# A change to a kernel

A Trainium2 kernel in raw Bass. Each change is traced through the code before it is run; then its result is given, and at the end why.

## The inputs

From the reference program:

~~~python
D_MODEL = 1024
BATCH = 1
SEQ = 512
DEPTH = 1
MIX_WIDTH = D_MODEL
SSM_WIDTH = MIX_WIDTH // 2
SSM_GROUP = 16
SSM_GROUPS = SSM_WIDTH // SSM_GROUP
SSM_STATE = 64
ATTN_WIDTH = MIX_WIDTH - SSM_WIDTH
HEAD_DIM = 64
N_Q_HEADS = ATTN_WIDTH // HEAD_DIM
N_KV_HEADS = 2
Q_PER_KV = N_Q_HEADS // N_KV_HEADS
KV_WIDTH = N_KV_HEADS * HEAD_DIM
IN_WIDTH = SSM_WIDTH + ATTN_WIDTH + 2 * KV_WIDTH
WINDOW = 128
BLOCK = 128
ROPE_DIM = HEAD_DIM // 4
ROPE_THETA = 500000.0
D_FF = -(-8 * D_MODEL // (3 * 256)) * 256
NORM_EPS = 1e-6
DT_MIN = 1e-3
DT_MAX = 1e-1
MASK_VALUE = -1e30
DEPTH_2 = 2
N_MIXERS = 2
N_ATTN_LAYERS = (DEPTH_2 + 1) // 2
N_HGRN_LAYERS = DEPTH_2 // 2
ATTN_HEAD_DIM = 64
ATTN_HEADS = D_MODEL // ATTN_HEAD_DIM
DILATED_PATTERNS = ((128, 1), (512, 4), (2048, 16))
N_GROUPS = len(DILATED_PATTERNS)
ROPE_THETA_2 = 10000.0
HGRN_EXPAND = 128
HGRN_HEADS = D_MODEL // HGRN_EXPAND
HGRN_DK = HGRN_EXPAND
HGRN_DV = D_MODEL // HGRN_HEADS
HGRN_CHUNK = 64
def setup_inputs(seed=0):
    out = dict(first_inputs(seed))
    for name, value in second_inputs(seed + 1).items():
        if name != "x":
            out[name + "_2"] = value
    return out
def setup_inputs(seed=0):
    import zlib
    import numpy as np
    out = dict(_drawn_inputs(seed))
    spreads = {}
    factors = {'ssm_lambda_re': 200.0,
     'b_glu': 5.164,
     'attn_sinks': 7.005,
     'hgrn_norm_g_2': 67.866,
     'lb_logits_2': 8.0,
     'ssm_lambda_im': 35.104,
     'ssm_log_dt': 40.856,
     'ssm_b_re': 48.376,
     'ssm_b_im': 48.768,
     'ssm_c_re': 48.768,
     'ssm_c_im': 48.928}
    for name, (base, spread) in spreads.items():
        noise = np.random.default_rng([zlib.crc32(name.encode()), seed]).standard_normal(out[name].shape)
        drawn = base * np.exp(spread * noise) if base else spread * noise
        out[name] = __import__('jax').numpy.asarray(drawn.astype(out[name].dtype))
    for name, factor in factors.items():
        out[name] = (out[name] * factor).astype(out[name].dtype)
    return out
~~~

## The kernel

This version passes the check below. Parts that the changes do not touch are left out, as marked.

~~~python
from contextlib import ExitStack
import numpy as np
import concourse.bass as bass
from concourse import mybir
P = 128
T = 512
D = 1024
DC = D // P
TB = T // P
CLASSES = 4
assert CLASSES == TB
HALF = 512
# ... lines 13 to 20 left out
HEAD_PAIRS = 8
# ... lines 22 to 43 left out
        self.before = before
# ... lines 45 to 49 left out
def plan():
# ... lines 51 to 53 left out
    rows += [("attn_in", 5 * HEAD_PAIRS, 8, [2, 2, 2, 2, 1] * 2), ("attn_out", 4, 8, [2, 2])]
# ... lines 55 to 72 left out
def build(nc, w, x_in, gains_in, lam_in, sink_in, bc_in, c_in, pos_in, iota_in, const_in, freq_in, mask_in, rope2_in,
# ... lines 74 to 82 left out
    XH_AT = WL_AT + 16 * KB
    XL_AT = XH_AT + 16 * KB
    H_AT = XL_AT + 16 * KB
    Y_AT = H_AT + 16 * KB
# ... lines 87 to 100 left out
    x_hi = at("x_hi", XH_AT, [DC, T], f32r)
    x_lo = at("x_lo", XL_AT, [DC, T], f32r)
# ... lines 103 to 139 left out
    o2 = at("o2", Y_AT, [HEAD_PAIRS, T])
# ... lines 141 to 227 left out
    XB = counts([("w_in", 8), ("w_glu", 4), ("w_out", 8), ("gate_up", 8), ("attn_in", 8), ("attn_out", 8),
# ... lines 229 to 339 left out
    OUT_PAIRED = ("attn_out", "hgrn_out")
# ... lines 341 to 369 left out
        after = [s for s in STAGES.values() if s.before is st] if c == len(st.body) - 1 else []
# ... lines 371 to 391 left out
    with nc.Block() as block:
        @block.sync
        def _(sp):
# ... lines 395 to 398 left out
            for name, st in STAGES.items():
# ... lines 400 to 417 left out
                if name == "attn_out":
# ... lines 419 to 427 left out
        def _(pool):
# ... lines 429 to 443 left out
            def send(pa, old):
                pool.wait_ge(p2_ready, TB * pa + TB)
                if not (isinstance(pa, int) and pa == 0):
                    pool.wait_ge(weights_ready, pa)
                pool.sem_inc(sums_sent, 1)
                for b in range(TB):
                    pool.dma_start(far_stat[:, b, :, :], class_stat[32 * b:32 * b + 32, old, :, :, :]).then_inc(far_ready, 16)
# ... lines 451 to 457 left out
        def _(pe):
            def slab(st, c, i, xs=None):
                slot, per = (st.slab0 + c) % 2, st.cum[-1]
                pe.wait_ge(wlo_ready, st.slab0 + c + 1 + len(st.body) * i)
                hi, lo = xs or (x_hi, x_lo)
# ... lines 463 to 485 left out
            def first_slab(st, xs, ready, before, beside=None, chunks=None):
# ... lines 487 to 489 left out
                hi, lo = xs or (x_hi, x_lo)
# ... lines 491 to 504 left out
            def first_pair(st, ready, before, beside=None):
                pe.wait_ge(whi_ready, st.slab0 + 1)
                for c, k in PAIR_ORDER:
# ... lines 508 to 512 left out
                    for m in range(2):
# ... lines 514 to 516 left out
                        pe.matmul(o, w_hi[:, slot, a:a + P], x_hi[:, k, :], start=k == 0, stop=False, skip_group_check=True)
                    if k == 0:
                        pe.wait_ge(wlo_ready, st.slab0 + c + 1)
                    for m in range(2):
                        o, a = ps[:, four_banks(st, 2 * c + m), :], (m * DC + k) * P
                        pe.matmul(o, w_lo[:, slot, a:a + P], x_hi[:, k, :], start=False, stop=False, skip_group_check=True)
                    if c == 0:
                        pe.wait_ge(ready, before + k + 1)
                    for m in range(2):
                        o, a = ps[:, four_banks(st, 2 * c + m), :], (m * DC + k) * P
                        last = pe.matmul(o, w_hi[:, slot, a:a + P], x_lo[:, k, :], start=False, stop=k == DC - 1,
# ... lines 528 to 532 left out
            def out_chunk(st, xs, c, k):
                slot = (st.slab0 + c) % 2
                pe.wait_ge(xlo_ready, XB[st.name] + k + 1)
                if k == 0:
                    pe.wait_ge(wlo_ready, st.slab0 + c + 1)
                hi, lo = xs
                for m in range(2):
                    if (c, k) == (0, 0):
                        pe.wait_ge(tile_free[st.reader], st.free0 + m - 1)
                    o, a = ps[:, bank_of(st, 2 * c + m), :], (m * DC + k) * P
                    pe.matmul(o, w_lo[:, slot, a:a + P], hi[:, k, :], start=k == 0, stop=False)
                    pe.matmul(o, w_hi[:, slot, a:a + P], lo[:, k, :], start=False, stop=False)
                    last = pe.matmul(o, w_hi[:, slot, a:a + P], hi[:, k, :], start=False, stop=k == DC - 1)
                    if k == DC - 1:
                        last.then_inc(tile_done, 1)
# ... lines 548 to 625 left out
            def w_in_slab(c):
                slot = (st.slab0 + c) % 2
                pe.wait_ge(wlo_ready, st.slab0 + c + 1)
                for m in range(2):
# ... lines 630 to 633 left out
                    for k in range(st.kc):
# ... lines 635 to 639 left out
                        pe.matmul(o, w_lo[:, slot, a:a + P], x_hi[:, k, :], start=k == 0, stop=False)
                        pe.matmul(o, w_hi[:, slot, a:a + P], x_lo[:, k, :], start=False, stop=False)
                        last = pe.matmul(o, w_hi[:, slot, a:a + P], x_hi[:, k, :], start=False, stop=k == st.kc - 1)
# ... lines 643 to 727 left out
            def glu_part(s):
                for unit in range(GLU_FROM[s], GLU_FROM[s + 1]):
# ... lines 730 to 740 left out
                    pe.matmul(o, w_lo[:, slot, a:a + P], x_hi[:, k, :], start=k == 0, stop=False)
                    pe.matmul(o, w_hi[:, slot, a:a + P], x_lo[:, k, :], start=False, stop=False)
                    last = pe.matmul(o, w_hi[:, slot, a:a + P], x_hi[:, k, :], start=False, stop=k == 3)
# ... lines 744 to 784 left out
                if c == 0:
                    row_sum("pre_ffn", k)
                elif k == 4:
                    turn_row(1)
                elif k == 6:
                    spread_rstd("pre_ffn")
            for n in range(2):
                if n == 0:
                    dense("gate_up0", "gate_up", beside=beside_pair)
                else:
                    dense("gate_up1")
                dense(f"down{n}", None, (hid_hi, hid_lo), HB[str(n)])
            acc_sum("post_ffn")
            st = STAGES["attn_in"]
            def scores2(pa, old, b):
                near = NEAR2[b]
                if b == 0:
                    pe.wait_ge(rot_ready, 6 * pa + 6)
                for hh in range(2):
                    rows = slice(64 * hh, 64 * hh + 64)
                    pe.matmul(ps[:, 2 + hh, 0:near * P], qkv[rows, old, 0, b * P:(b + 1) * P],
                              qkv[rows, old, 1, (b + 1 - near) * P:(b + 1) * P], start=True, stop=True)
                for g in range(1, GROUPS):
                    for hh in range(2):
                        rows = slice(64 * hh, 64 * hh + 64)
                        last = pe.matmul(ps[:, 2 + hh, (1 + g) * P:(2 + g) * P], qkv[rows, old, 3 * g, b * P:(b + 1) * P],
                                         qkv[rows, old, 3 * g + 1, b * P:(b + 1) * P], start=True, stop=True)
                last.then_inc(s2_done, 1)
            def turn2(pa, b):
                pe.wait_ge(p2_ready, TB * pa + b + 1)
                if not (isinstance(pa, int) and pa == 0 and b == 0):
                    pe.wait_ge(p2t_ready, 2 * TB * pa + 2 * b)
                for hh in range(2):
                    for a in range(NEAR2[b] + 2):
                        last = pe.transpose(ps[:, 5 + hh, a * P:(a + 1) * P], p2[:, hh, a * P:(a + 1) * P], ident)
                    last.then_inc(p2t_done, 1)
            def values2(pa, old, b):
                near = NEAR2[b]
                if b == 0:
                    pe.wait_ge(vtok_ready, 3 * pa + 3)
                pe.wait_ge(p2t_ready, 2 * TB * pa + 2 * b + 2)
                if not (isinstance(pa, int) and pa == 0 and b == 0):
                    pe.wait_ge(o2_ready, TB * pa + b)
                for a in range(near):
                    for hh in range(2):
                        value = slice(64 * hh, 64 * hh + 64)
                        pe.matmul(ps[value, 4, 0:P], v_tok[:, old, 0, b + 1 - near + a, value],
                                  p2_t[:, hh, a * P:(a + 1) * P], start=a == 0, stop=a == near - 1)
                for g in range(1, GROUPS):
                    a = near + g - 1
                    for hh in range(2):
                        value = slice(64 * hh, 64 * hh + 64)
                        last = pe.matmul(ps[value, 4, P:2 * P], v_tok[:, old, g, b, value],
                                         p2_t[:, hh, a * P:(a + 1) * P], start=g == 1, stop=g == GROUPS - 1)
                last.then_inc(o2_done, 1)
            def turn_value(p, sub, t):
                pe.wait_ge(tile_free["act"], st.free0 + PAIR_TILES * p + t + 1)
                if not (isinstance(p, int) and p == 0 and t == 2):
                    pe.wait_ge(vtok_ready, 3 * p + t // 3)
                if joins(p) and t == 2:
                    pe.wait_ge(near_scaled, p - 1)
                if joins(p) and t == 5:
                    pe.wait_ge(joined, p - 1)
                for b in range(TB):
                    last = pe.transpose(ps[:, 7, b * P:(b + 1) * P], qkv[:, sub, t, b * P:(b + 1) * P], ident)
                last.then_inc(vt2_done, 1)
            def spread_weights(bank, n):
                for b in range(TB):
                    last = pe.transpose(ps[:, bank, b * P:(b + 1) * P], wide[n][:, b * P:(b + 1) * P], ident)
                return last
            def attention(p, sub, i, project, attend):
                old, pa = 1 - sub, p - 1
                for j in range(10):
# ... lines 858 to 864 stand in the diff
                        if j == 1:
                            turn_value(pa, old, 8)
                        if joins(p) and j == 3:
                            pe.wait_ge(vtok_ready, 3 * p)
                            pe.wait_ge(weights_ready, pa)
                            spread_weights(7, 0).then_inc(near_spread, 1)
                        if joins(p) and j == 5:
                            if project:
                                pe.wait_ge(vtok_ready, 3 * p + 1)
                            else:
                                pe.wait_ge(near_scaled, pa)
                            spread_weights(7, 1).then_inc(far_spread, 1)
                    if project and j in (4, 7) and not first(p):
                        turn_value(p, sub, j - 2)
                    if project and j <= 8 and not (first(p) and j < 4):
                        project_tile(p, sub, i, j)
                    elif first(p) and j == 0:
# ... lines 882 to 892 stand in the diff
                if m == 0:
                    pe.wait_ge(wlo_ready, st.slab0 + 5 * p + j // 2 + 1)
                pe.wait_ge(tile_free["act"], st.free0 + 9 * p + j - (3 if first(p) else 1))
                o = ps[:, pair_bank(st, p, sub, j), :]
                for k in range(DC):
                    a = (m * DC + k) * P
                    pe.matmul(o, w_lo[:, slot, a:a + P], x_hi[:, k, :], start=k == 0, stop=False)
                    pe.matmul(o, w_hi[:, slot, a:a + P], x_lo[:, k, :], start=False, stop=False)
                    last = pe.matmul(o, w_hi[:, slot, a:a + P], x_hi[:, k, :], start=False, stop=k == DC - 1)
                last.then_inc(tile_done, 1)
            read_out(st.before, st)
            attention(0, 0, 0, True, False)
            attention(1, 1, 0, True, True)
            with pe.Fori(0, HEAD_PAIRS // 2 - 1) as i:
                attention(2 * i + 2, 0, i + 1, True, True)
                attention(2 * i + 3, 1, i + 1, True, True)
            attention(HEAD_PAIRS, 0, 0, False, True)
            for k in range(3):
                out_chunk(STAGES["attn_out"], (x_hi, x_lo), 1, k)
            pe.wait_ge(joined, HEAD_PAIRS - 1)
            pe.wait_ge(weights_ready, HEAD_PAIRS)
            spread_weights(7, 0).then_inc(near_spread, 1)
            spread_weights(5, 1).then_inc(far_spread, 1)
            for k in range(3, DC - 1):
                out_chunk(STAGES["attn_out"], (x_hi, x_lo), 1, k)
            for c in range(2):
                out_chunk(STAGES["attn_out"], (x_hi, x_lo), c, DC - 1)
            def dense_normed(name, part, layer, xs=None, hid=None, operand=None, begun=0):
                st, mean, var = STAGES[name], f"mean_{part}_{layer}", f"var_{part}_{layer}"
                out, nth = YB[f"out_{part}_{layer}"], MEANS[mean]
                paired = name in OUT_PAIRED
                if not paired and (operand or hid is not None):
                    first_slab(st, xs, hid_ready if hid is not None else xlo_ready,
                               hid if hid is not None else XB[operand], None, range(begun, st.kc))
                hi, lo = xs or (x_hi, x_lo)
                shift_point = (4, 2) if paired else shift_at(st)
                for t in range(4 if paired else st.body[0], DC):
                    c, m = divmod(t, st.body[0])
                    slot = (st.slab0 + c) % 2
                    if paired and t == 4:
                        pe.wait_ge(half_lo, OUT_PAIRED.index(name) + 1)
                    elif m == 0 or paired and t == 5:
                        pe.wait_ge(wlo_ready, st.slab0 + c + 1)
                    if t < 2:
                        bank_read(st, t)
                    else:
                        pe.wait_ge(tile_free[st.reader], st.free0 + t - (3 if paired else 1))
                    o = ps[:, bank_of(st, t), :]
                    for k in range(st.kc):
                        if (t, k) == shift_point:
                            pe.wait_ge(root_ready, SK[mean])
                            pe.wait_ge(y_ready, out + 1)
                            pe.matmul(ps[:, SUM, :], ones, y[:, 0, :], start=True, stop=True).then_inc(acc_summed, 1)
                        if (t, k) == fold_at(st):
                            pe.wait_ge(root_ready, SK[mean] + 1)
                            pe.wait_ge(folded, nth + 1)
                            token_sum(MEAN, acc, True, False)
                            token_sum(SUM, acc_sq, True, False)
                        a = (m * st.kc + k) * P
                        pe.matmul(o, w_lo[:, slot, a:a + P], hi[:, k, :], start=k == 0, stop=False, skip_group_check=True)
                        pe.matmul(o, w_hi[:, slot, a:a + P], lo[:, k, :], start=False, stop=False, skip_group_check=True)
                        last = pe.matmul(o, w_hi[:, slot, a:a + P], hi[:, k, :], start=False, stop=k == st.kc - 1,
                                         skip_group_check=True)
                    last.then_inc(tile_done, 1)
                pe.wait_ge(y_ready, out + DC)
                token_sum(MEAN, y[:, DC - 1, :], False, True).then_inc(mean_ready, 1)
                j = SB[var] + DC - 1
                pe.wait_ge(sq_ready, j + 1)
                token_sum(SUM, sq[:, j % 2, :], False, True).then_inc(sq_used, 1)
                pe.wait_ge(mean4_ready, nth + 1)
                spread(SPREAD_MEAN, mean4).then_inc(mean_spread, 1)
                spread_rstd(var)
            def norm_and_ffn(layer, proj, up, down):
# ... lines 966 to 970 left out
            norm_and_ffn("a", "attn_out", "up_a", "down_a")
            st = STAGES["hgrn_in"]
            O_BANK = SUM
            def hgrn_tile(hd, par, j, chunks):
# ... lines 975 to 980 left out
                for k in chunks:
                    a = (m * DC + k) * P
                    pe.matmul(o, w_lo[:, slot, a:a + P], x_hi[:, k, :], start=k == 0, stop=False)
                    pe.matmul(o, w_hi[:, slot, a:a + P], x_lo[:, k, :], start=False, stop=False)
                    last = pe.matmul(o, w_hi[:, slot, a:a + P], x_hi[:, k, :], start=False, stop=k == DC - 1)
                if DC - 1 in chunks:
                    last.then_inc(tile_done, 1)
            def step(hd, par, project, attend):
                a, old = hd - 1, 1 - par
                o_bank = O_BANK if project else O_LAST
                if project:
# ... lines 992 to 994 left out
                if attend:
# ... lines 996 to 998 left out
                    for b in range(TB):
                        sl = slice(b * P, (b + 1) * P)
                        last = pe.matmul(ps[:, 2, sl], k_dec[:, old, sl], q_dec[:, old, sl], start=True, stop=True)
                    last.then_inc(a_done, 1)
                    pe.wait_ge(tile_free["act"], st.free0 + 3 * a + 3)
                    for n, src in enumerate((k_dec, hg_v)):
                        for b in range(TB):
                            sl = slice(b * P, (b + 1) * P)
                            last = pe.transpose(ps[:, 3 + n, sl], src[:, old, sl], ident)
                    last.then_inc(ht_done, 1)
                if project:
# ... lines 1010 to 1012 left out
                if attend:
# ... lines 1014 to 1021 left out
                    if not project:
# ... lines 1023 to 1030 left out
                if project:
                    hgrn_tile(hd, par, 2, range(DC - 1 if attend else DC))
                if attend:
                    pe.wait_ge(st_ready, a + 1)
                    for c in range(1, 8):
                        sl = slice(c * CHUNK, (c + 1) * CHUNK)
                        last = pe.matmul(ps[:, o_bank, sl], state[:, c, :], q_dec[:, old, sl], start=False, stop=c == 7,
                                         skip_group_check=True)
                    last.then_inc(oh_done, 1)
                    if project:
# ... lines 1041 to 1045 left out
            def out_part(c, chunks):
                for k in chunks:
                    out_chunk(STAGES["hgrn_out"], (xo_hi, xo_lo), c, k)
            def first_triple():
                pe.wait_ge(whi_ready, st.slab0 + 1)
                for c, k in TRIPLE_ORDER:
# ... lines 1052 to 1056 left out
                    for j in js:
# ... lines 1058 to 1060 left out
                        pe.matmul(o, w_hi[:, slot, a:a + P], x_hi[:, k, :], start=k == 0, stop=False, skip_group_check=True)
                    if k == 0:
                        pe.wait_ge(wlo_ready, st.slab0 + c + 1)
                    for j in js:
                        o, a = ps[:, four_banks(st, j), :], (j % 2 * DC + k) * P
                        pe.matmul(o, w_lo[:, slot, a:a + P], x_hi[:, k, :], start=False, stop=False, skip_group_check=True)
                    if c == 0:
                        pe.wait_ge(xlo_ready, XB["hgrn_in"] + k + 1)
                    for j in js:
                        o, a = ps[:, four_banks(st, j), :], (j % 2 * DC + k) * P
                        last = pe.matmul(o, w_hi[:, slot, a:a + P], x_lo[:, k, :], start=False, stop=k == DC - 1,
# ... lines 1072 to 1088 left out
        def _(act):
# ... lines 1090 to 1106 left out
            def part_hi(event, c, src, scale=1.0):
                act.activation(chunk(x_hi, c), src, ACT.Copy, scale=scale).then_inc(xhi_ready, 1)
# ... lines 1109 to 1236 left out
                    for c in range(2):
                        body(st, c, 0)
                    with act.Fori(1, st.trips) as i:
                        trip(i, False)
                else:
                    run(act, st, trip)
            rest("w_out")
            act.wait_ge(y_ready, YB["w_out"] + DC)
            square("post_mix", 0, y[:, DC - 1, :])
            take_root("post_mix", 1, D)
            split_hi(STAGES["gate_up0"], 0, 0)
            for c in range(DC):
                act.wait_ge(y_ready, YB["res_mix"] + c + 1)
                part_hi("gate_up", c, h[:, c, :], gain("g_pre_ffn", c))
                square("pre_ffn", c, h[:, c, :])
            act.wait_ge(sq_used, SB["pre_ffn"] + DC)
            act.activation(root[0:1, :], ps[0:1, SUM, :], ACT.Copy).then_inc(row_ready, 1)
            split_hi(STAGES["gate_up0"], 1, 0)
            act.wait_ge(row_turned, 1)
            act.activation(root4, ps[:, ROW, 0:TB], ACT.Sqrt, bias=eps[:, 0:1], scale=1.0 / D).then_inc(root_ready, 1)
            for n in range(2):
                def gated(st, c, i, n=n):
                    k = c + 2 * i
                    act.wait_ge(gate_scaled, HB[str(n)] + k + 1)
                    act.activation(tmp[:, 2, :], tmp[:, 0, :], ACT.Silu).then_inc(silu_ready, 1)
                    act.wait_ge(hid_pre, HB[str(n)] + k + 1)
                    if n:
                        act.wait_ge(tile_done, st.tile0)
                    act.activation(chunk(hid_hi, k), tmp[:, 3, :], ACT.Copy).then_inc(hid_half, 1)
                rest(f"gate_up{n}", gated)
                rest(f"down{n}")
            act.wait_ge(y_ready, YB["ffn"] + DC)
            square("post_ffn", 0, y[:, DC - 1, :])
            take_root("post_ffn", 1, D)
            st = STAGES["attn_in"]
            split_hi(st, 0, 0)
            for c in range(DC):
                act.wait_ge(y_ready, YB["res_ffn"] + c + 1)
                part_hi("attn_in", c, h[:, c, :])
                if c < 4:
                    act.dma_start((rope_c, rope_s, rope_cc, rope_sc)[c][:, :], rope2_in[:, c]).then_inc(rope2_ready, 16)
            def attention(p, sub, i, project, attend):
                old, pa = 1 - sub, p - 1
                for j in range(10):
                    if first(p) and j == 0:
                        split_hi(st, 1, 0)
                    if project and j <= 8 and j % 2 == 0 and not (first(p) and j <= 2):
                        c = 5 * sub + j // 2
                        n0 = st.slab0 + c + 1
                        act.wait_ge(raw_ready[n0 % 2], 16 * (n0 // 2 + 1 + 5 * i))
                        act.wait_ge(tile_done, st.tile0 + 9 * p + j)
                        act.activation(w_hi[:, n0 % 2, :], raw[:, n0 % 2, :], ACT.Copy).then_inc(whi_ready, 1)
                    if attend and j == 1:
                        value_out(pa, old, 8)
                    if project and j in (4, 7):
                        value_out(p, sub, j - 2)
                    if not project and j == 0:
                        split_hi(STAGES["attn_out"], 0, 0)
                    if attend and j in (1, 3, 5, 7):
                        b = j // 2
                        near = NEAR2[b]
                        act.wait_ge(max2_ready, TB * pa + b + 1)
                        for hh in range(2):
                            act.activation(p2[:, hh, 0:near * P], ps[:, 2 + hh, 0:near * P], ACT.Exp,
                                           bias=near_max[:, old, hh, b:b + 1], scale=0.125,
                                           accum_out=near_sum[:, old, hh, b:b + 1])
                            last = act.activation(p2[:, hh, near * P:(near + 2) * P], ps[:, 2 + hh, 2 * P:4 * P], ACT.Exp,
                                                  bias=class_stat[:, old, b, hh, 0:1], scale=0.125,
                                                  accum_out=class_stat[:, old, b, hh, 1:2])
                        last.then_inc(p2_ready, 1)
                    if attend and joins(p) and j == 1:
                        mix_weights(pa)
                    if not project and j == 7:
                        act.wait_ge(p2_ready, TB * HEAD_PAIRS)
# ... lines 1311 to 1318 stand in the diff
                        if j >= 3:
                            bank, tile = to_classes(bank), in_classes(tile)
                        last = act.activation(tile, bank, ACT.Copy)
                        if j % 3 != 2:
                            n = 2 * (j // 3) + j % 3
                            if not (isinstance(p, int) and p == 0 and n < 2):
                                act.wait_ge(rot_ready, 6 * p + n - 1)
                            turned = in_classes(swapped[:, n % 2, :]) if j >= 3 else swapped[:, n % 2, :]
                            for a in range(4):
                                to, at_ = 32 * a, 32 * (a ^ 1)
                                last = act.activation(turned[to:to + 32], bank[at_:at_ + 32], ACT.Copy)
                        last.then_inc(tile_free["act"], 1)
                if not project:
                    mix_weights(HEAD_PAIRS)
            def value_out(p, sub, t):
                act.wait_ge(vt2_done, 3 * p + t // 3 + 1)
                act.activation(v_tok[:, sub, t // 3, :, :].rearrange("p a c -> p (a c)"), ps[:, 7, :],
                               ACT.Copy).then_inc(vtok_ready, 1)
            def mix_weights(nth):
                act.wait_ge(mix_half, nth)
                both = mix[:, 1:3, :].rearrange("p a b -> p (a b)")
                act.activation(both, both, ACT.Exp).then_inc(mix_exp, 1)
            def output_hi(c):
                act.wait_ge(joined, c + 1)
                part_hi("attn_out", c, o2[:, c, :])
            attention(0, 0, 0, True, False)
            attention(1, 1, 0, True, True)
            with act.Fori(0, HEAD_PAIRS // 2 - 1) as i:
                attention(2 * i + 2, 0, i + 1, True, True)
                attention(2 * i + 3, 1, i + 1, True, True)
            attention(HEAD_PAIRS, 0, 0, False, True)
            output_hi(DC - 1)
            def hidden(key):
                def body(st, c, i):
                    for m in range(2):
                        t = 2 * c + m
                        k = t + 4 * i
                        act.wait_ge(tile_done, st.tile0 + t + 4 * i + 1)
                        act.wait_ge(hid_ready, HB[key] + k - 1)
                        act.activation(tmp[:, t % 2, :], ps[:, bank_of(st, t), :], ACT.Relu).then_inc(tile_free["act"], 1)
                        act.drain()
                        act.activation(chunk(hid_hi, k), tmp[:, t % 2, :], ACT.Square).then_inc(hid_half, 1)
                return body
            def flat_trips(st, body):
                paired = st.name in OUT_PAIRED
                if paired:
                    slot = st.slab0 % 2
                    act.wait_ge(raw_ready[slot], 16 * (st.slab0 // 2 + 2))
                    act.wait_ge(tile_done, st.tile0 + st.cum[1])
                    for half, done in enumerate((half_hi, whi_ready)):
                        cols = slice(SLAB // 2 * half, SLAB // 2 * half + SLAB // 2)
                        act.activation(w_hi[:, slot, cols], raw[:, slot, cols], ACT.Copy).then_inc(done, 1)
                    split_hi(st, 0, 1)
                for i in range(st.trips):
                    for c in range(len(st.body)):
                        begun = paired and (i, c) != (1, 1)
                        if not (st is LAST and i == st.trips - 1 and c == len(st.body) - 1) and not begun:
                            split_hi(st, c, i)
                        body(c, i)
            def normed_out(name, layer, part):
                st, var, out = STAGES[name], f"var_{part}_{layer}", YB[f"out_{part}_{layer}"]
                nth = MEANS[f"mean_{part}_{layer}"]
                shift, _ = shift_at(st)
                def body(c, i):
                    for m in range(st.body[c]):
                        t = st.cum[c] + m + st.cum[-1] * i
                        if t == shift:
                            act.wait_ge(acc_summed, nth + 1)
                            act.activation(root[:, :], ps[:, SUM, :], ACT.Copy, scale=1.0 / P).then_inc(root_ready, 1)
                        if t >= shift:
                            for d in range(shift + 1) if t == shift else (t,):
                                act.wait_ge(y_ready, out + max(d, shift) + 1)
                                square(var, d, y[:, d, :])
                flat_trips(st, body)
                act.wait_ge(var4_ready, nth + 1)
                act.activation(root4, var4, ACT.Sqrt, bias=eps[:, 1:2], scale=1.0).then_inc(root_ready, 1)
            def normed(layer, part, n, after):
                for c in range(DC):
# ... lines 1397 to 1400 left out
                    if after:
                        act.activation(x_hi[:, c, :], y[:, c, :], ACT.Identity, scale=g, bias=b).then_inc(xhi_ready, 1)
# ... lines 1403 to 1428 left out
            norm_and_ffn("a", "attn_out", "up_a", "down_a", 0, "hgrn_in")
            st = STAGES["hgrn_in"]
            def step(hd, par, i, project, attend):
                a = hd - 1
                banks = [ps[:, four_banks(st, j) if first(hd) else (st.tile0 + 3 * par + j) % 2, :] for j in range(3)]
                if project:
# ... lines 1435 to 1444 left out
                if project and not (isinstance(hd, int) and hd < 2):
                    head_hi(hd - 2)
                if project:
# ... lines 1448 to 1452 left out
                if attend:
                    act.wait_ge(oh_done, a + 1)
                    act.activation(sq[:, 0, :], ps[:, SUM if project else O_LAST, :], ACT.Square).then_inc(sq_ready, 1)
                if project:
# ... lines 1457 to 1477 left out
        def _(dve):
# ... lines 1479 to 1500 left out
            def part_lo(event, c, src):
                dve.wait_ge(xhi_ready, XB[event] + c + 1)
                tt(chunk(x_lo, c), src, chunk(x_hi, c).bitcast(f32), ALU.subtract).then_inc(xlo_ready, 1)
            def part_lo_gain(event, c, src, scale):
                dve.wait_ge(xhi_ready, XB[event] + c + 1)
                stt(x_lo[:, c, :], src, scale, x_hi[:, c, :].bitcast(f32), ALU.mult, ALU.subtract).then_inc(xlo_ready, 1)
# ... lines 1507 to 1785 left out
            part_lo("w_glu", 0, tmp[:, 2, :])
            part_lo("w_glu", 1, tmp[:, 3, :])
            ssm_chunk(2)
            rotate_q1(1)
            part_lo("w_glu", 2, tmp[:, 2, :])
# ... lines 1791 to 1825 left out
            part_lo("w_glu", 3, tmp[:, 3, :])
# ... lines 1827 to 1849 left out
            part_lo("w_out", 0, y[:, 0, :])
            part_lo("w_out", 1, y[:, 1, :])
# ... lines 1852 to 1859 left out
            for c in range(2, 4):
                part_lo("w_out", c, y[:, c, :])
# ... lines 1862 to 1918 left out
            def attn_lo(c):
                part_lo("attn_in", c, h[:, c, :])
# ... lines 1921 to 1949 left out
            far_sum = far_stat[:, :, :, 1].rearrange("p b h -> p h b")
            lows, mixed, totals = (mix[:, n, :].rearrange("p (h b) -> p h b", h=2) for n in (0, 2, 4))
            def weights_begin(pair, sub):
                if isinstance(pair, int) and pair == HEAD_PAIRS - 1:
                    for arrived in last_far:
                        dve.wait_ge(arrived, 8 * TB)
                else:
                    dve.wait_ge(far_ready, 64 * pair + 64)
                tt(lows, near_max[:, sub], far_max, ALU.min)
                settle()
                tt(mix[:, 1, :], mix[:, 0, :], flat_heads(near_max[:, sub]), ALU.subtract)
                tt(mixed, lows, far_max, ALU.subtract).then_inc(mix_half, 1)
            def weights_end(pair, sub):
                dve.wait_ge(mix_exp, pair + 1)
                tt(mix[:, 3, :], mix[:, 1, :], flat_heads(near_sum[:, sub]), ALU.mult)
                tt(totals, mixed, far_sum, ALU.mult)
                settle()
                tt(mix[:, 3, :], mix[:, 3, :], mix[:, 4, :], ALU.add)
                settle()
                dve.reciprocal(mix[:, 4, :], mix[:, 3, :])
                settle()
                for n in range(2):
                    part, inverse = (mix[:, k, :].rearrange("p (h b) -> p h b", h=2).unsqueeze(3).to_broadcast([P, 2, TB, 64])
                                     for k in (1 + n, 4))
                    last = tt(wide[n].rearrange("p (b h d) -> p h b d", b=TB, h=2), part, inverse, ALU.mult)
                last.then_inc(weights_ready, 1)
            def scale_near(pair, sub):
                dve.wait_ge(near_spread, pair + 1)
                tt(o_near[:, sub, :], o_near[:, sub, :], ps[:, 7, :], ALU.mult).then_inc(near_scaled, 1)
            def add_far(pair, sub, bank):
                dve.wait_ge(far_spread, pair + 1)
                tt(o_far[:, sub, :], o_far[:, sub, :], ps[:, bank, :], ALU.mult)
                settle()
                tt(chunk(o2, pair), o_near[:, sub, :], o_far[:, sub, :], ALU.add).then_inc(joined, 1)
            def attention(p, sub, i, project, attend):
                old, pa = 1 - sub, p - 1
                for j in range(10):
                    if attend and j in (2, 4, 6, 8):
                        b = j // 2 - 1
                        width = (NEAR2[b] + 2) * P
                        for hh in range(2):
                            dve.wait_ge(p2t_done, 2 * TB * pa + 2 * b + hh + 1)
                            dve.tensor_copy(p2_t[:, hh, 0:width], ps[:, 5 + hh, 0:width]).then_inc(p2t_ready, 1)
                    if attend and j in (1, 3, 5, 7):
                        b = j // 2
                        near = NEAR2[b]
                        st_ = stat[:, b % 2, :]
                        dve.wait_ge(s2_done, TB * pa + b + 1)
                        dve.sem_inc(s2_seen, 1)
                        for hh in range(2):
                            close, far = ps[:, 2 + hh, 0:near * P], ps[:, 2 + hh, 2 * P:4 * P]
                            dve.tensor_tensor_reduce(close, close, m2[:, 2 * P - near * P:2 * P], 1.0, -3.0e38, ALU.add, ALU.max,
                                                     st_[:, hh:hh + 1])
                            dve.tensor_tensor_reduce(far, far, m_class, 1.0, -3.0e38, ALU.add, ALU.max, st_[:, 2 + hh:3 + hh])
                        settle()
                        ts(near_max[:, old, :, b], st_[:, 0:2], -0.125, None, ALU.mult)
                        ts(class_stat[:, old, b, :, 0], st_[:, 2:4], -0.125, None, ALU.mult).then_inc(max2_ready, 1)
                    if not project and j == 1:
                        split_lo(STAGES["attn_out"], 0, 0)
                    if attend and joins(p):
                        if j == 1:
                            weights_begin(pa - 1, sub)
                            if not project:
                                weights_end(pa - 1, sub)
                        if j == 3:
                            scale_near(pa - 1, sub)
                        if j == 6:
                            add_far(pa - 1, sub, 7)
                    if not project and j == 9:
                        weights_begin(pa, old)
                        weights_end(pa, old)
                    if attend and j in (3, 5, 7, 9):
                        b = (j - 3) // 2
# ... lines 2023 to 2030 stand in the diff
                        c = 5 * sub + j // 2
                        n0 = st.slab0 + c + 1
                        dve.wait_ge(whi_ready, st.slab0 + 5 * p + j // 2 + 2)
                        tt(w_lo[:, n0 % 2, :], raw[:, n0 % 2, :], w_hi[:, n0 % 2, :].bitcast(f32), ALU.subtract) \
                            .then_inc(wlo_ready, 1)
                    if project and j >= 1 and (j - 1) % 3 != 2:
                        dve.wait_ge(tile_free["act"], st.free0 + 9 * p + j)
                        if first(p) and j == 1:
                            dve.wait_ge(rope2_ready, 64)
                        tile = qkv[:, sub, j - 1, :]
                        n = 2 * ((j - 1) // 3) + (j - 1) % 3
                        cos, sin = (rope_c, rope_s) if j < 4 else (rope_cc, rope_sc)
                        tt(tmp[:, 0, :], swapped[:, n % 2, :], sin[:, :], ALU.mult)
                        tt(tile, tile, cos[:, :], ALU.mult)
                        settle()
                        tt(tile, tile, tmp[:, 0, :], ALU.add).then_inc(rot_ready, 1)
                        settle()
                    if attend and project and joins(p) and j == 1:
                        weights_end(pa - 1, sub)
                if not project:
                    settle()
                    scale_near(pa, old)
                    add_far(pa, old, 5)
            attention(0, 0, 0, True, False)
            attention(1, 1, 0, True, True)
            with dve.Fori(0, HEAD_PAIRS // 2 - 1) as i:
                attention(2 * i + 2, 0, i + 1, True, True)
                attention(2 * i + 3, 1, i + 1, True, True)
            attention(HEAD_PAIRS, 0, 0, False, True)
            part_lo("attn_out", DC - 1, o2[:, DC - 1, :])
            def hidden(key):
                def body(st, c, i):
                    for m in range(2):
                        t = 2 * c + m
                        k = t + 4 * i
                        dve.wait_ge(hid_half, HB[key] + k + 1)
                        tt(tmp[:, 2 + t % 2, :], tmp[:, t % 2, :], tmp[:, t % 2, :], ALU.mult)
                        settle()
                        tt(chunk(hid_lo, k), tmp[:, 2 + t % 2, :], chunk(hid_hi, k).bitcast(f32), ALU.subtract) \
                            .then_inc(hid_ready, 1)
                return body
            def normed_out(name, layer, part):
                st, var, nth = STAGES[name], f"var_{part}_{layer}", MEANS[f"mean_{part}_{layer}"]
                shift, _ = shift_at(st)
                paired = st.name in OUT_PAIRED
                def third_lo(half):
                    slot, cols = st.slab0 % 2, slice(SLAB // 2 * half, SLAB // 2 * half + SLAB // 2)
                    if half == 0:
                        dve.wait_ge(half_hi, OUT_PAIRED.index(st.name) + 1)
                    else:
                        dve.wait_ge(whi_ready, st.slab0 + 3)
                    tt(w_lo[:, slot, cols], raw[:, slot, cols], w_hi[:, slot, cols].bitcast(f32), ALU.subtract) \
                        .then_inc((half_lo, wlo_ready)[half], 1)
                def shifted(c):
                    if part == "mix":
                        stt(y[:, c, :], h[:, c, :], ALPHA, root[:, :], ALU.mult, ALU.subtract)
                    else:
                        tt(y[:, c, :], y[:, c, :], root[:, :], ALU.subtract)
                def fold(c):
                    tt(acc, y[:, 0, :] if c == 1 else acc, y[:, c, :], ALU.add)
                    j = SB[var] + c
                    dve.wait_ge(sq_ready, j + 1)
                    tt(acc_sq, sq[:, (j - 1) % 2, :] if c == 1 else acc_sq, sq[:, j % 2, :], ALU.add) \
                        .then_inc(sq_used, 2 if c == 1 else 1)
                    settle()
                def body(c, i):
                    for m in range(st.body[c]):
                        t = st.cum[c] + m + st.cum[-1] * i
                        bank = ps[:, bank_of(st, t), :]
                        dve.wait_ge(tile_done, st.tile0 + t + 1)
                        if t < shift and part == "mix":
                            stt(y[:, t, :], h[:, t, :], ALPHA, bank, ALU.mult, ALU.add).then_inc(tile_free["dve"], 1)
                        else:
# ... lines 2104 to 2133 left out
            def layer_norm(layer, part, n, after):
# ... lines 2135 to 2143 left out
                if part == "mix":
                    next_lo(STAGES[{"a": "attn_out", "h": "hgrn_out"}[layer]], 1)
# ... lines 2146 to 2152 left out
                for c in range(DC):
# ... lines 2154 to 2156 left out
                    if after and c < 2:
# ... lines 2158 to 2160 left out
                        part_lo(after, c, h[:, c, :])
# ... lines 2162 to 2164 left out
                    elif after and c > 2:
                        part_lo(after, c - 1, h[:, c - 1, :])
                    if c + 2 < DC:
                        settle()
                if after:
                    part_lo(after, DC - 1, h[:, DC - 1, :])
# ... lines 2171 to 2192 left out
            norm_and_ffn("a", "attn_out", "up_a", "down_a", 0, "hgrn_in")
# ... lines 2194 to 2209 left out
            def step(hd, par, project, attend):
                a, old = hd - 1, 1 - par
                if project:
                    split_next(hd, par, 1 if first(hd) else 0)
                if attend:
                    dve.wait_ge(a_done, a + 1)
                    tt(tmp[:, 3, :], ps[:, 2, :], a_mask[:, :], ALU.mult).then_inc(a_ready, 1)
                    if project and not (isinstance(hd, int) and hd < 2):
                        head_lo(hd - 2)
                    dve.wait_ge(kv_done, a + 1)
                    for c in range(7):
                        kv = ps[:, 5 + c % 2, (c // 2) * P:(c // 2 + 1) * P]
                        decay = f_cum[:, old, CHUNK * c + CHUNK - 1:CHUNK * c + CHUNK]
# ... lines 2223 to 2229 left out
                if project:
# ... lines 2231 to 2245 left out
                if attend and project and not (isinstance(hd, int) and hd == HG_HEADS - 1):
# ... lines 2247 to 2302 left out
def layout(a):
# ... lines 2304 to 2323 left out
    w["attn_out"] = slabs(a["attn_w_out_2"][0], 8, np.arange(8), 2)
# ... lines 2325 to 2372 left out
~~~

## The check

Each version is built for the chip and then run in the instruction-level simulator with its race detector on. The run must end, and the outputs must be finite and agree with the reference within bounds. A version can fail by a data race, a semaphore race, a deadlock, NaN or inf, wrong values, a read of memory that it has not written, or a refusal by the build. The simulator fills memory that was never written with NaN and refuses most reads of bytes that still belong to an earlier tile. The race detector takes semaphore waits and drains, with what follows from them, as order. Queue order serves between TensorE's matmuls and transposes, except in the row-tile case below; on another engine it does not order a compute instruction's write after an earlier compute instruction's read, whatever the distance. It also counts as data races, when nothing orders them, two engines on one PSUM bank and 32-partition quadrant, reads included; two matmuls from different row tiles of one tiling mode into one bank and quadrant; and two Pool instructions in which different Q7 cores both read or both write the same 16 partitions, the cores being counted from each operand's start partition. A wait on an engine's compute instruction covers its earlier compute instructions. Most reads of SBUF or PSUM bytes last written under another tensor's name are refused, padding included.

## Change 1, to the kernel above

~~~diff
--- before.py
+++ after.py
@@ -858,7 +858,7 @@
                     if attend:
                         if j in (2, 4, 6, 8):
                             turn2(pa, j // 2 - 1)
-                        if j in (1, 3, 5, 7):
+                        if (j in (1, 3, 5, 7) if project else j in (1, 2, 4, 6)):
                             scores2(pa, old, j // 2)
                         if j in (3, 5, 7, 9):
                             values2(pa, old, (j - 3) // 2)
@@ -882,11 +882,11 @@
                         first_pair(st, xlo_ready, XB["attn_in"])
                     if first(p) and j in (4, 7):
                         turn_value(p, sub, j - 2)
-                    if not project and 2 <= j <= DC:
+                    if not project and 1 <= j < DC:
                         out = STAGES["attn_out"]
-                        if j == 2:
+                        if j == 1:
                             read_out(out.before, out)
-                        out_chunk(out, (x_hi, x_lo), 0, j - 2)
+                        out_chunk(out, (x_hi, x_lo), 0, j - 1)
             def project_tile(p, sub, i, j):
                 c = 5 * sub + j // 2
                 slot, m = (st.slab0 + c) % 2, j % 2
@@ -1311,8 +1311,8 @@
                         act.wait_ge(weights_ready, HEAD_PAIRS - 1)
                         for b in range(TB // 2, TB):
                             act.dma_start(far_stat[:, b, :, :], class_stat[32 * b:32 * b + 32, 1, :, :, :]).then_inc(last_far[1], 16)
-                    if not project and 1 <= j < DC:
-                        output_hi(j - 1)
+                    if not project and j < DC - 1:
+                        output_hi(j)
                     if project and j <= 8:
                         act.wait_ge(tile_done, st.tile0 + 9 * p + j + 1)
                         bank, tile = ps[:, pair_bank(st, p, sub, j), :], qkv[:, sub, j, :]
@@ -2023,8 +2023,8 @@
                         dve.wait_ge(o2_done, TB * pa + b + 1)
                         dve.tensor_copy(o_near[:, old, b * P:(b + 1) * P], ps[:, 4, 0:P])
                         dve.tensor_copy(to_classes(o_far[:, old, :])[:, b, :], ps[:, 4, P:2 * P]).then_inc(o2_ready, 1)
-                    if not project and 1 <= j < DC:
-                        part_lo("attn_out", j - 1, o2[:, j - 1, :])
+                    if not project and j < DC - 1:
+                        part_lo("attn_out", j, o2[:, j, :])
                     if first(p) and j == 0:
                         split_lo(st, 1, 0)
                     if project and j <= 8 and j % 2 == 0 and not (first(p) and j <= 2):
~~~

### Trace

1. Hunks in diff order.
   - PE, `scores2` condition: when `project` is false the four calls sit at j = 1, 2, 4, 6 (were 1, 3, 5, 7). This touches banks 2 and 3 and `s2_done`.
   - PE, `out_chunk(out, ..., 0, k)`: k = j-1 at j = 1..7 (was k = j-2 at j = 2..8), with `read_out` at j = 1. This touches the output banks of tiles 0 and 1, and the waits on `xlo_ready` and `wlo_ready`.
   - ACT, `output_hi(j)` at j = 0..6 (was c = j-1 at j = 1..7). It reads `o2`, writes `x_hi`, waits `joined` and raises `xhi_ready`.
   - DVE, `part_lo("attn_out", j, ...)` at j = 0..6 (was c = j-1). It writes `x_lo` and raises `xlo_ready`.
   
   All four hunks act only in `attention(HEAD_PAIRS, 0, 0, False, True)`: p = 8, sub = 0, pa = 7, old = 1.

2. Index coverage. `j // 2` over 1, 2, 4, 6 gives b = 0, 1, 2, 3, each once. `out_chunk` gives k = 0..6, and the two calls after the loop give k = 7 for c = 0 and 1. ACT and DVE give c = 0..6, then `output_hi(DC - 1)` and the last `part_lo` give 7. All counts are unchanged.

3. PE order is now: j1 scores 0; j2 turn 0, scores 1; j3 values 0; j4 turn 1, scores 2; j5 values 1; j6 turn 2, scores 3; j7 values 2; j8 turn 3; j9 values 3. Does scores 1 overwrite banks 2 and 3 while ACT still reads scores 0? At j = 2 `turn2` stands before `scores2` and executes `pe.wait_ge(p2_ready, TB * pa + b + 1)` = 29. ACT raises it on its last `Exp` of b = 0, and those reads waited for `max2_ready`, so DVE's in-place adds are over too. For b = 2 the wait is 30, for b = 3 it is 31. Both are in place.

4. Can ACT overwrite `p2` for b = 1 while the transposes of b = 0 read it? ACT waits `max2_ready` 30, DVE waits `s2_done` 30, and that increment is on a matmul issued after turn 0. The Trainium skill's TensorE page says matmuls complete in program order, and a wait covers the earlier instructions. The same chain orders reuse of `stat[:, b % 2, :]`: scores 2 follows `p2_ready` 30, hence `max2_ready` 30, hence the `ts` reads of b = 0. No gap appears.

5. Row tiles: `scores2` contracts rows 0-63 into bank 2 and rows 64-127 into bank 3. The move mixes no row tiles within a bank. The c = 1 output chunks come after turn 3, which waits `p2_ready` 32, whatever banks they use.

6. `x_hi` is overwritten one step sooner. Formerly ACT j = 1 passed `value_out(pa, old, 8)` first, which waits for a PE instruction behind every projection. At j = 0 that wait has not happened. Are projection reads of `x_hi` still open? In attention(7), j = 8, ACT ran `act.wait_ge(tile_done, st.tile0 + 9 * p + j + 1)` = tile0 + 72, raised by the last matmul of the last projection tile. Every `x_hi` and `x_lo` read for attn_in is therefore complete. DVE's write of `x_lo` chunk 0 waits `xhi_ready` from that ACT instruction and inherits the order.

7. Source data: `output_hi(c)` keeps `act.wait_ge(joined, c + 1)`. On entry `joined` is 6 (attention(7) joined pair 5), so c = 0..5 are written. c = 6 needs 7, raised by DVE `add_far(6, 0, 7)` at j = 6. DVE's own `part_lo` of chunk 6 stands after `add_far` in the j = 6 body, and waits `xhi_ready`, which follows `joined` 7. That closes both the circular wait and the same-engine read after write of `o2`.

8. Deadlock, first trips. DVE j = 0 now blocks on ACT j = 0. ACT first does `split_hi(STAGES["attn_out"], 0, 0)`. Its body is left out, but it stood at j = 0 before any attend work in the old order too. `joined` 1 is old. PE j = 1: scores 0 waits `rot_ready` 48, given in attention(7); `turn_value` waits `tile_free` 72, also given; `out_chunk` k = 0 waits `xlo_ready` XB+1 from DVE j = 0. `wlo_ready` slab0+1 came from attention(7) j = 8, where slab 40 of the attn_in count is split. DVE's `split_lo` stays at j = 1 and concerns the next slab.
   DVE j = 1: max 0, `split_lo`, weights for pair 6 (ACT `mix_weights(7)` follows its exp 0), then part 1 after ACT's chunk 1. PE j = 2: turn 0, scores 1, then k = 1. No cycle so far.

9. Middle and end. DVE j = 3 needs scores 1 (PE j2), `near_spread` 7 (PE j3, issued ahead of `out_chunk` k = 2), and values 0 (PE j3). k = 2 needs only DVE j2. PE j = 5 waits `near_scaled` 7 from DVE j3; its spread precedes k = 4. DVE j = 6 needs turn 2 (PE j6) and `far_spread` 7 (PE j5). PE j6's k = 5 needs DVE j5. PE j7's k = 6 needs DVE j6, and its values 2 needs the `p2_t` copies that head DVE j6. ACT j6 waits for DVE's `add_far`, which needs nothing from ACT j6. DVE j7 takes scores 3 from PE j6; turn 3 takes ACT j7. The chain advances.

10. Output banks at j = 1. Are they free of attn_in reads? `turn_value` at the same j waited `tile_free["act"]` for all 72 tiles, ahead of `read_out`. The mapping in `bank_of` and `four_banks` is left out; the attend work of j = 1 uses banks 2, 3 and 7, a subset of what the old order ran beside these open groups.

11. A lost wait: DVE's former `part_lo` at j = 7 waited on ACT after exp 3. Do `weights_begin` and `weights_end` at j = 9 still see `near_max` and `near_sum` of b = 3? DVE j = 8 waits `p2t_done` of turn 3, which waited `p2_ready` 32, which waited `max2_ready` 32. Both DVE's and ACT's writes are covered. `wide` is rewritten at j = 9 after `far_spread` 7, so PE's reads are done. On ACT, the j = 7 DMA keeps its own waits on `p2_ready` and `weights_ready`.

12. No reader of `s2_seen` is printed, and the SP lines for the last statistics are left out; the increments keep their number and order, so nothing printed points to a fault there.

13. Weighing: no fault found. The riskiest new access is ACT's write of `x_hi` chunk 0 at j = 0, closed by the `tile_done` wait at tile0 + 72 in attention(7). Next is scores b beside exp b-1, closed by `turn2` standing before it with its `p2_ready` wait. The forecast is that the version passes; what risk remains lies in lines left out.

Verdict before the run: it passes the check (chance of passing: 92 in 100).

### Result

The version passed the check. It also gave the right result on a Trainium2 chip.

## Why change 1 passed

A near version failed with a data race:

~~~text
RaceCondition: Single-core race (core 0)
READ(qkv_85) without proper synchronization with prior op WRITE(qkv_85) which is DVE instruction #1246, but this READ is only synchronized with DVE instructions through #1243.
Prior Instruction I-11669 : DVE TensorTensor out=[dt.float32@qkv_85_set+8192:[[9216, 128], [1, 512]]] in=[dt.float32@qkv_85_set+8192:[[9216, 128], [1, 512]], dt.float32@rope_cc_143_set:[[512, 128], [1, 512]]] op=AluOpType.mult 
[cut]
~~~

From that version to this one:

~~~diff
--- before.py
+++ after.py
@@ -860,5 +860,5 @@
                             turn2(pa, j // 2 - 1)
                         if (j in (1, 3, 5, 7) if project else j in (1, 2, 4, 6)):
-                            scores2(pa, old, (j if project else j + 1) // 2)
+                            scores2(pa, old, j // 2)
                         if j in (3, 5, 7, 9):
                             values2(pa, old, (j - 3) // 2)
~~~

The easiest place to break was `scores2` in the last call, `attention(HEAD_PAIRS, 0, 0, False, True)`. There j no longer follows 1, 3, 5, 7, yet the third argument must still give 0, 1, 2, 3. `j // 2` over j = 1, 2, 4, 6 does so. Block 0 matters twice: it has to be computed, and only `if b == 0:` executes `pe.wait_ge(rot_ready, 6 * pa + 6)`. With pa = 7 that is 48, raised by DVE's last rotary add of attention(7), and it covers all query and key tiles of `old` = 1.

The near version passed `(j if project else j + 1) // 2`, which gives 1, 1, 2, 3. Block 0 and its wait drop out. The message names a DVE multiply by `rope_cc`, in place on `qkv`. Read in elements, offset 8192 with a row of 9216 is sub 1, tile 7, the key tile `3 * g + 1` of g = 2. The read was ordered only through DVE #1243, the write is #1246. The reader is cut off; likely it is the first score matmul on that tile.

The rule is from the message and the check: a cross-engine read needs a wait that covers the write. The code puts that wait in block 0 alone. In the earlier pairs `project` is true and both versions pass j // 2.

The trace in hindsight. The forecast was right. Step 2 decided it with step 8: "gives b = 0, 1, 2, 3, each once" and "scores 0 waits `rot_ready` 48", the two facts the near version breaks. Step 3 closes the reuse of banks 2 and 3 with 29, 30 and 31, and step 6 closes the early `x_hi` write: 9 * 7 + 8 + 1 = 72; both recount correctly. Step 8 leaned on the left-out body of `split_hi`, step 10 on the left-out bank mapping, and step 12 on the left-out SP lines for the last statistics. The pass settles these doubts for the checker; the separate chip run gave the right result.

To carry over. When a call moves to other loop steps and its block index is computed from the step, list the index for every step. Check that the block carrying the only wait is still called, and called first.
